# A change to a kernel

A Trainium2 kernel in Tile. Each change is traced through the code before it is run; then its result is given, and at the end why.

## The inputs

From the reference program:

~~~python
D_MODEL = 1024
BATCH = 1
SEQ = 128
DEPTH = 1
DEC_BATCH = 1
DEC_SEQ = 512
PAST_LEN = 256
GRID_W = 64
POS_BASE = 10000.0
EPS = 1e-6
HG_HEADS = 4
HG_DK = 128
HG_DV = 128
HG_WIDTH = HG_HEADS * HG_DV
HG_CHUNK = 16
SG_GROUPS = 4
SG_WIDTH = 512
SG_GROUP_DIM = SG_WIDTH // SG_GROUPS
SG_CHUNK = 128
POOL_WINDOWS = (2, 4, 8, 16)
POOL_WIDTH = 512
POOL_GROUP_DIM = POOL_WIDTH // len(POOL_WINDOWS)
N_BRANCH = 3
IN_COLS = 5 * HG_WIDTH + 2 * SG_WIDTH + POOL_WIDTH + N_BRANCH * D_MODEL
D_FF = 2816
CONV_WIDTH = 3
N_MOD = 6
kernel_name = "hybrid_hgrn2_sgmlp_pool_diffusion_step"
_drawn_inputs = setup_inputs
def setup_inputs(seed: int = 0) -> dict:
    key = jax.random.key(seed)
    ks = jax.random.split(key, 32)
    f32 = jnp.float32
    nrm = lambda k, shape, s: jax.random.normal(k, shape, f32) * s
    D = D_MODEL
    return {
        'x_prompt': nrm(ks[0], (BATCH, SEQ, D), 1.0),
        'x_sample': nrm(ks[1], (DEC_BATCH, DEC_SEQ, D), 1.0),
        'c': nrm(ks[2], (DEC_BATCH, D), 1.0),
        'state_hgrn': nrm(ks[3], (DEC_BATCH, DEPTH, 2, HG_HEADS, HG_DK, HG_DV), 0.5),
        'c_ctx': nrm(ks[4], (D,), 1.0),
        'norm_mix': 1.0 + nrm(ks[5], (DEPTH, D), 0.05),
        'norm_ffn': 1.0 + nrm(ks[6], (DEPTH, D), 0.05),
        'w_ada': nrm(ks[7], (DEPTH, D, N_MOD * D), 0.5 * D ** -0.5),
        'b_ada': nrm(ks[8], (DEPTH, N_MOD * D), 0.02),
        'w_in': nrm(ks[9], (DEPTH, D, IN_COLS), D ** -0.5),
        'lb_logits': nrm(ks[10], (DEPTH, 2, HG_WIDTH), 0.5),
        'hg_norm': 1.0 + nrm(ks[11], (DEPTH, HG_DV), 0.05),
        'w_branch_hg': nrm(ks[12], (DEPTH, HG_WIDTH, D), HG_WIDTH ** -0.5),
        'w_branch_sg': nrm(ks[13], (DEPTH, SG_WIDTH, D), SG_WIDTH ** -0.5),
        'w_branch_pool': nrm(ks[14], (DEPTH, POOL_WIDTH, D), POOL_WIDTH ** -0.5),
        'w_out': nrm(ks[15], (DEPTH, D, D), D ** -0.5),
        'sg_norm': 1.0 + nrm(ks[16], (DEPTH, SG_WIDTH), 0.05),
        'sg_w': nrm(ks[17], (DEPTH, SG_GROUPS, SG_CHUNK, SG_CHUNK), SG_CHUNK ** -0.5),
        'sg_b': 1.0 + nrm(ks[18], (DEPTH, SG_GROUPS, SG_CHUNK), 0.1),
        'pool_w': nrm(ks[19], (DEPTH, len(POOL_WINDOWS), POOL_GROUP_DIM, POOL_GROUP_DIM), POOL_GROUP_DIM ** -0.5),
        'pool_scale': 1.0 + nrm(ks[20], (DEPTH, POOL_WIDTH), 0.1),
        'ffn_up': nrm(ks[21], (DEPTH, D, 2 * D_FF), D ** -0.5),
        'ffn_conv_w': nrm(ks[22], (DEPTH, CONV_WIDTH, 2 * D_FF), CONV_WIDTH ** -0.5),
        'ffn_conv_b': nrm(ks[23], (DEPTH, 2 * D_FF), 0.02),
        'ffn_down': nrm(ks[24], (DEPTH, D_FF, D), D_FF ** -0.5),
        'final_norm': 1.0 + nrm(ks[25], (D,), 0.05),
    }
def setup_inputs(seed=0):
    import zlib
    import numpy as np
    out = dict(_drawn_inputs(seed))
    spreads = {}
    factors = {'state_hgrn': 25.202,
     'norm_ffn': 4.078,
     'hg_norm': 8.0,
     'sg_norm': 8.0,
     'sg_b': 5.271,
     'pool_scale': 4.014,
     'ffn_conv_b': 8.0}
    for name, (base, spread) in spreads.items():
        noise = np.random.default_rng([zlib.crc32(name.encode()), seed]).standard_normal(out[name].shape)
        drawn = base * np.exp(spread * noise) if base else spread * noise
        out[name] = __import__('jax').numpy.asarray(drawn.astype(out[name].dtype))
    for name, factor in factors.items():
        out[name] = (out[name] * factor).astype(out[name].dtype)
    return out
~~~

## The kernel

This version passes the check below. Parts that the changes do not touch are left out, as marked.

~~~python
from contextlib import ExitStack
import numpy as np
import concourse.bass as bass
import concourse.tile as tile
from concourse import mybir
from concourse._compat import with_exitstack
F32 = mybir.dt.float32
F32R = mybir.dt.float32r
I32 = mybir.dt.int32
AF = mybir.ActivationFunctionType
ALU = mybir.AluOpType
PSUM = bass.MemoryType.PSUM
P = 128
D = 1024
KD = D // P
TS, TP = 512, 128
T = TS + TP
NT = T // P
HALF = T // 2
GAP = 4
TF = T + GAP
H = HALF
DFF = 2816
NFF = DFF // P
HK = KD // 2
WBUFS = 9
NH = 4
# ... lines 28 to 31 left out
OFF_Q, OFF_FF, OFF_FB, OFF_ZI, OFF_ZG, OFF_ZU, OFF_ZV, OFF_ZP, OFF_GATE = (
    0, 512, 1024, 1536, 2048, 2560, 3072, 3584, 4096)
LEVELS = (1, 2, 4, 8, 16, 32, 64)
B = 32
SMALL = 5
# ... lines 37 to 50 left out
def block_kernel(ctx: ExitStack, tc, x_prompt, x_sample, state, w_ada, w_in, w_bhg, w_bsg,
# ... lines 52 to 56 left out
    def pool(stack, name, bufs=1, space=None, side="left"):
        kw = {"side": side}
        if space is not None:
            kw = {"space": space}
        return stack.enter_context(tc.tile_pool(name=name, bufs=bufs, reuse_waits="tile", **kw))
# ... lines 62 to 67 left out
    dram = ctx.enter_context(tc.tile_pool(name="dram", bufs=1, space=bass.MemoryType.DRAM))
# ... lines 69 to 99 left out
    def wraw(parts, nk, pl=None, bufs=4):
        raw = (pl or wpool).tile([P, 1024], F32, tag="raw", name="raw", bufs=bufs)
        n = sum(src.shape[-1] for _, src in parts)
        dst = raw[:, 0:nk * n].rearrange("p (a b) -> p a b", a=nk)
        for c0, src in parts:
            nc.sync.dma_start(dst[:, :, c0:c0 + src.shape[-1]], src)
        return dst
    def wpair(raw):
        nk, n = raw.shape[1:]
        return tuple(wpool.tile([P, 1024], F32R, tag="w", name=name, bufs=WBUFS)[:, 0:nk * n]
                     .rearrange("p (a b) -> p a b", a=nk) for name in ("wh", "wl"))
    def wsplit(raw):
        ws = wpair(raw)
# ... lines 113 to 116 left out
    def cols_unit(w, c0, nk=KD):
        return (w, ((c0, P),), 0, nk)
    def rows_unit(w, n, q):
        return (w, ((n * 512, 512),), 2 * q, 2)
    def unit_parts(u):
        w, spans, k0, nk = u
        at, parts = 0, []
        for c0, n in spans:
            parts.append((at, w[k0 * P:(k0 + nk) * P, c0:c0 + n].rearrange("(k p) c -> p k c", p=P)))
            at += n
        return parts
# ... lines 128 to 142 left out
    def unit(u, ahead=2):
        fetch(1)
        got, ws = fetched.pop(0)
        assert got[1:] == u[1:] and got[0] is u[0]
        fetch(ahead)
        return ws
    def mm3(out, ws, xs, first, last, more=False):
        (wh, wl), (xh, xl) = ws, xs
        nc.tensor.matmul(out, lhsT=wh, rhs=xh, start=first, stop=False, skip_group_check=more)
        nc.tensor.matmul(out, lhsT=wh, rhs=xl, start=False, stop=False, skip_group_check=more)
        nc.tensor.matmul(out, lhsT=wl, rhs=xh, start=False, stop=last, skip_group_check=more)
    now, due = [0], []
    def later(n, fn):
        at = now[0] + n
        i = sum(d <= at for d, _ in due)
        due.insert(i, (at, fn))
    def tick():
        now[0] += 1
        while due and due[0][0] <= now[0]:
            due.pop(0)[1]()
# ... lines 163 to 165 left out
    def features(ps, ws, xs, spans, nk=KD):
        for i, (a, b) in spans:
            for k in range(nk):
                mm3(ps[:, i, 0:b - a], ws(k) if callable(ws) else tuple(w[:, k, :] for w in ws),
                    tuple(x[:, k, a:b] for x in xs), k == 0, k == nk - 1)
                if k % 2 == 1:
                    tick()
    def tokens(w, n, xs, tile_, done, ahead=True):
        ws = [unit(rows_unit(w, n, q), 0) for q in range(4)]
# ... lines 175 to 210 left out
    def ada(raw, k0, ps, mixed=True):
        nk, n = raw.shape[1:]
        for k in range(nk):
            w = raw[:, k, :].rearrange("p (a g c) -> p g a c" if mixed else "p (g a c) -> p g a c", g=4, c=32)
            for g in range(4):
                tile_ = slice(32 * g, 32 * g + 32)
                nc.tensor.matmul(ps[tile_, 0:n // 4], lhsT=cs[:, k0 + k, :], rhs=w[:, g], start=(k0 + k == 0),
                                 stop=(k0 + k == KD - 1), tile_position=(0, 32 * g))
    sc1, sh1, sc2, sh2 = (keep.tile([P, KD, 2], F32, name=n) for n in ("sc1", "sh1", "sc2", "sh2"))
    b1 = keep.tile([P, 48], F32, name="b1")
    def per_feature(ps, n):
        tr = small.tile([P, 256], F32, tag="tr", name="tr", bufs=2)
        nc.vector.transpose(tr[:, 0:n * 32], ps[:, 0:n * 32])
        return tr[:, 0:n * 32].rearrange("p (a c) -> p a c", c=32)[:, :, 0:2]
    def wide(a):
        return a.rearrange("p (k v) -> p k v", v=1).to_broadcast([P, a.shape[-1], 2])
    def set_shift(sh, base, j, t):
        n = t.shape[1]
        nc.vector.tensor_tensor(sh[:, j:j + n, :], t, wide(par("b_ada", base * KD + j, n)), op=ALU.add)
    def set_scale(sc, base, gain, j, t):
        n = t.shape[1]
        jj = base * KD + j
        nc.vector.tensor_tensor(sc[:, j:j + n, :], t, wide(b1[:, jj:jj + n]), op=ALU.add)
        nc.vector.tensor_tensor(sc[:, j:j + n, :], sc[:, j:j + n, :], wide(par(gain, j, n)), op=ALU.mult)
    gscr = dram.tile([2, 2, D], F32, name="gscr")
# ... lines 236 to 241 left out
    ZS = ((0, (0, HALF)), (1, (HALF, T)))
    hx = (hpool.tile([P, KD, T], F32R, name="h1h"), hpool.tile([P, KD, T], F32R, name="h1l"))
# ... lines 244 to 246 left out
    def modulate1(k, between=lambda: None):
# ... lines 248 to 251 left out
        for v, a, b in ((0, 0, TS), (1, TS, T))[k == 0:]:
            nc.scalar.activation(full[:, a:b], xnT[:, k, a:b], AF.Identity,
                                 bias=sh1[:, k, v:v + 1], scale=sc1[:, k, v:v + 1])
        nc.scalar.activation(hx[0][:, k, :], full, AF.Copy)
        between()
        nc.vector.tensor_tensor(hx[1][:, k, :], full, hx[0][:, k, :].bitcast(F32), op=ALU.subtract)
    rs, xns, pts = {}, {}, {}
    def positions(i):
        nc.vector.tensor_tensor(xts[i][:, 0:512], xts[i][:, 0:512], pps[i][:], op=ALU.add)
        nc.vector.tensor_tensor(xts[i][:, 512:], xts[i][:, 512:], ctab[:], op=ALU.add)
    def factor(i):
# ... lines 263 to 265 left out
        rsqrt_mean(rs[i][:], ss[:], D)
    def scaled(i):
        xns[i] = spool.tile([P, D], F32, tag="xn", name="xn", bufs=3)
# ... lines 269 to 273 left out
    def transposed1(i, halves=(0, 1)):
        for hf in halves:
            copy = (nc.scalar.copy, nc.vector.tensor_copy)[hf]
            copy(xnT[:, hf * 4:hf * 4 + 4, i * P:(i + 1) * P], pts[i][hf][:])
    def conditioning():
        csig = keep.tile([P, 16], F32, name="csig")
        nc.scalar.activation(csig[:], par("c", 0, 16), AF.Sigmoid)
        nc.vector.tensor_tensor(cs[:, :, 0:2], par("c", 0, 16).rearrange("p (k v) -> p k v", v=2),
                                csig[:].rearrange("p (k v) -> p k v", v=2), op=ALU.mult)
        nc.vector.tensor_scalar(b1[:], par("b_ada", 0, 48), 1.0, None, op0=ALU.add)
    def mod1():
        for k in range(KD):
            ps = psB.tile([P, 64], F32, tag="ada", name="ps_ada", bufs=2)
            for half in range(2):
                ada(araw.pop(0), 4 * half, ps)
                if half == 1:
                    t = per_feature(ps, 2)
                    set_shift(sh1, 0, k, t[:, 0:1, :])
                    set_scale(sc1, 1, "norm_mix", k, t[:, 1:2, :])
                    if k:
                        modulate1(k)
                yield
    mods = mod1()
    with tc.manual_schedule(engines={mybir.EngineType.Activation, mybir.EngineType.DVE, mybir.EngineType.Pool}):
        nc.scalar.activation(rowsr[:], rows_[:], AF.Copy)
# ... lines 299 to 320 left out
        next(mods)
# ... lines 322 to 325 left out
        next(mods)
        transpose1(4)
        wh, wl = wpair(wzv[0])
        ws = wh, wl
        nc.scalar.activation(wh, wzv[0], AF.Copy)
# ... lines 331 to 335 left out
        next(mods)
        next(mods)
    zv_ps = {i: psA.tile([P, 512], F32, tag="zv", name=f"zv{i}", bufs=6) for i in range(5)}
    for k in range(KD):
# ... lines 340 to 349 left out
        for i in range(NT):
            tok = slice(i * P, (i + 1) * P)
            if k:
                mm3(zv_ps[i][:], tuple(x[:, k, tok] for x in hx), tuple(w[:, k % 2, :] for w in ws), False, k == KD - 1)
            elif i == 0:
                for x, w in ((0, 0), (0, 1), (1, 0)):
                    for r in range(NT):
                        nc.tensor.matmul(zv_ps[r][:], lhsT=hx[x][:, k, r * P:(r + 1) * P], rhs=ws[w][:, k % 2, :],
                                         start=(x + w == 0), stop=False)
            if i == 1:
                next(mods, None)
                next(mods, None)
    lb = keep.tile([P, 8], F32, name="lb")
    lb1 = keep.tile([P, 8], F32, name="lb1")
    tc.keep_in_program_order(nc.vector.tensor_tensor(lbe[:], par("lb", 0, 8), par("lb", 0, 8), op=ALU.subtract))
    nc.gpsimd.memset(lbr[:], float(np.e))
# ... lines 366 to 368 left out
    nc.vector.tensor_tensor(lb[:], lbe[:], lbe[:], op=ALU.subtract)
    nc.vector.tensor_scalar(lb1[:], lb[:], -1.0, 1.0, op0=ALU.mult, op1=ALU.add)
# ... lines 371 to 379 left out
    zk = pool(zst, "zk", side="right")
    def store_v(i, ps):
        vt = zk.tile([P, T], F32, tag="u", name="v", bufs=7)[:, 0:512]
        nc.scalar.activation(vt, ps, AF.Copy)
        nc.sync.dma_start(vscr[:, i, :], vt)
    zi_ps = [psA.tile([P, 512], F32, tag="zv", name="zi", bufs=6) for i in range(NT)]
    for q in range(4):
        ws = unit(rows_unit(w_in, OFF_ZI // 512, q), min(2, 3 - q))
        for k in (2 * q, 2 * q + 1):
            for i in range(NT):
                mm3(zi_ps[i][:], tuple(x[:, k, i * P:(i + 1) * P] for x in hx), tuple(w[:, k % 2, :] for w in ws),
# ... lines 391 to 395 left out
    ps_px = pool(zps, "ps_px", bufs=1, space=PSUM)
    ps_q = pool(zps, "ps_q", bufs=5, space=PSUM)
    def px_tile(name="px"):
        return ps_px.tile([P, 2, 512], F32, tag="px", name=name)
    def q_tile():
        return ps_q.tile([P, 512], F32, tag="q", name="q")[:, 0:HALF]
    def halves(ap):
        return ap.rearrange("p (h c) -> p h c", h=2)
    x11, x12, x21, x22 = (xnT[:, a:a + HK, c:c + HALF] for a in (0, HK) for c in (0, HALF))
    zq1, zq2, zt3 = (tuple(zk.tile([P, HK, HALF], F32R, name=name + part) for part in "hl")
                     for name in ("zq1", "zq2", "zt3"))
    zq4 = tuple(x[:, 0:HK, HALF:] for x in hx)
# ... lines 408 to 417 left out
    z11, z21, z22 = (tuple(x[:, a:a + HK, c:c + HALF] for x in hx) for a, c in ((0, 0), (HK, 0), (HK, HALF)))
    merged = mpool.tile([P, KD, T], F32, tag="m", name="merged")
    sgw = zk.tile([P, NH, P], F32, tag="sgw", name="sgw", bufs=1)
    nc.sync.dma_start(sgw[:], sg_wT)
    sgb = zk.tile([P, NH, P], F32, tag="sgb", name="sgb", bufs=1)
    nc.sync.dma_start(sgb[:], sg_b)
    edge = zk.tile([P, 4, 2, 8], F32, name="edge")
    nc.sync.dma_start(edge[:], edge_c)
    def branch_operand(pl, name):
        return (pl.tile([P, NH, T], F32R, tag="oh", name=name + "h", bufs=1),
                pl.tile([P, NH, T], F32R, tag="ol", name=name + "l", bufs=1))
    osg = branch_operand(zk, "osg")
    zpairs = iter([OFF_ZU, OFF_ZU + 2 * P] + [OFF_GATE + D + j * P for j in range(0, KD, 2)]
                  + [OFF_ZP + 2 * P, OFF_GATE + 2 * D, OFF_ZP]
                  + [OFF_GATE + 2 * D + j * P for j in range(2, KD, 2)])
    def pair_forms():
        c0 = next(zpairs, None)
        if c0 is None:
            yield None
        raws = [wraw(unit_parts(cols_unit(w_in, c)), KD) for c in (c0, c0 + P)]
        a11, a12, a21, a22 = (half_of(r, n) for r in raws for n in range(2))
        sm = zk.tile([P, HK * P], F32, tag="s", name="s", bufs=1)[:].rearrange("p (k c) -> p k c", k=HK)
        nc.vector.tensor_tensor(sm, a21, a22, op=ALU.add)
        nc.vector.tensor_tensor(a21, a21, a11, op=ALU.add)
        f = {}
        def put(ws, *names):
            for n, name in enumerate(names):
                f[name] = tuple(half_of(w, n) for w in ws)
        put(wsplit(raws[0]), "A11", "A12")
        nc.vector.tensor_tensor(a11, a11, sm, op=ALU.add)
        nc.vector.tensor_tensor(a12, a12, a11, op=ALU.add)
        ws = wpool.tile([P, 1024], F32R, tag="w", name="ws", bufs=WBUFS)[:].rearrange("p (k c) -> p k c", k=KD)
# ... lines 450 to 452 left out
        yield f
        put(wsplit(raws[1]), "w", "A22")
        yield f
    pending = []
    def z_pair(done, extra=()):
        f = made.pop()
        extra = list(extra) + [lambda: None] * 2
        def product(bank, what, xs, first=False):
            for k in range(HK):
                mm3(bank, tuple(w[:, k, :] for w in f[what]), tuple(x[:, k, :] for x in xs),
                    first and k == 0, k == HK - 1, not first)
                if k % 2 == 1:
                    tick()
        a, b = q_tile(), q_tile()
        product(a, "A11", z11, True)
        product(b, "A12", z21, True)
        while pending:
            pending.pop(0)()
        g0, g1 = (zk.tile([P, T], F32, tag="u", name="z", bufs=7) for _ in range(2))
        ev = [zk.tile([P, HALF], F32, tag="ev", name="ev", bufs=3)[:] for _ in range(3)]
        nc.scalar.activation(ev[0], a, AF.Copy)
        c = q_tile()
        product(c, "s", zq1, True)
        forms = pair_forms()
        nc.scalar.activation(ev[1], c, AF.Copy)
        nc.vector.tensor_tensor(g0[:, 0:HALF], b, ev[0], op=ALU.add)
        product(a, "t", zq2)
        nc.scalar.activation(ev[2], a, AF.Copy)
        following = next(forms)
        extra[0]()
        product(c, "u", z22)
        if following:
            next(forms)
            made.append(following)
        nc.vector.tensor_tensor(g0[:, HALF:], c, ev[2], op=ALU.add)
        product(a, "w", zt3)
        nc.vector.tensor_tensor(g1[:, HALF:], a, ev[1], op=ALU.add)
        done(0, g0)
        extra[1]()
        def rest():
            product(a, "A22", zq4)
            done(1, g1, a)
        pending.append(rest)
    def activated(func):
        def done(n, g, a=None):
            if n == 0:
                nc.scalar.activation(g[:], g[:], func)
            else:
                nc.scalar.activation(g[:, HALF:], g[:, HALF:], func, scale=-1.0)
                nc.scalar.activation(g[:, 0:HALF], a, func, scale=-1.0)
        return done
    def spatial(g, u):
        px = px_tile()[:].rearrange("p a (b c) -> p (a b) c", c=P)
        for i in range(NT):
            nc.tensor.matmul(px[:, i, :], lhsT=vsg[:, i, g * P:(g + 1) * P], rhs=sgw[:, g, :], start=True, stop=True)
        mix = zk.tile([P, T], F32, tag="u", name="mix", bufs=7)[:].rearrange("p (a b) -> p a b", a=NT)
        bias = sgb[:, g:g + 1, :].to_broadcast([P, NT, P])
        nc.vector.scalar_tensor_tensor(mix, px[:, 0:NT, :], par("sg_norm", g), bias, op0=ALU.mult, op1=ALU.add)
        mixf = mix.rearrange("p a b -> p (a b)")
        nc.vector.tensor_tensor(mixf, mixf, u[:], op=ALU.mult)
        split(osg[0][:, g, :], osg[1][:, g, :], mixf)
# ... lines 514 to 558 stand in the diff
            nc.tensor.matmul(px[:, h, to:to + n], lhsT=pw[:, g, :], rhs=pooled[:, z0:z0 + n], start=True, stop=True)
        nc.scalar.activation(halves(opl[0][:, g, :]), px[:, :, 0:HALF], AF.Copy, scale=par("pool_scale", g))
        nc.vector.scalar_tensor_tensor(halves(opl[1][:, g, :]), px[:, :, 0:HALF], par("pool_scale", g),
                                       halves(opl[0][:, g, :].bitcast(F32)), op0=ALU.mult, op1=ALU.subtract)
    scratch_ = []
    def pooling(g, z):
        w = WINDOWS[g]
        if not scratch_:
            a = wide_scratch("pooling")
            scratch_.extend(a[:, n * ZW:(n + 1) * ZW] for n in range(4))
        zp, *ws = scratch_[g % 2], scratch_[2], scratch_[3]
        for a, b in ((0, ZA), (ZA + TS, ZB), (ZB + TP, ZW)):
            nc.vector.memset(zp[:, a:b], 0.0)
        for sign, src, a, b in z:
            nc.scalar.activation(zp[:, a + ZA:b + ZA] if b <= TS else zp[:, a + ZB - TS:b + ZB - TS], src, AF.Copy,
                                 scale=sign)
        s = zp
        lo, hi = 0, ZW
        m = 1
        while m < w:
# ... lines 579 to 581 left out
            nc.vector.tensor_tensor(s2[:, lo:hi], s[:, lo - a:hi - a], s[:, lo + b:hi + b], op=ALU.add)
            s = s2
            m *= 2
        e = w // 2
        for r, c0 in ((0, ZA), (1, ZA + TS - e)):
            step = ZB - ZA if r == 0 else ZB + TP - ZA - TS
            a = s
            view = bass.AP(a.tensor, a.offset + c0, [list(a.ap[0]), [step, 2], [1, e]])
            nc.vector.tensor_tensor(view, view, edge[:, g:g + 1, r, 0:e].to_broadcast([P, 2, e]), op=ALU.mult)
        for z0, n in ((ZA, TS), (ZB, TP)):
            nc.vector.scalar_tensor_tensor(zp[:, z0:z0 + n], s[:, z0:z0 + n], 1.0 / w, zp[:, z0:z0 + n],
                                           op0=ALU.mult, op1=ALU.subtract)
        later(8, lambda: pool_out(g, zp))
    ready = []
    def branch_weights(w_b, j):
        raw = wraw(unit_parts(cols_unit(w_b, j * P, NH)), NH)
        both = zk.tile([P, 2 * NH, P], F32R, tag="wb", name="wb", bufs=2)
        split(both[:, 0:NH, :], both[:, NH:, :], raw)
# ... lines 600 to 606 stand in the diff
            g, m = halves(gates[n][:]), merged[:, j + n, :]
            if j + n in apart:
                for i, (a, b) in ZS:
                    ps = q_tile()
                    for k in range(NH):
                        mm3(ps, tuple(w[:, k, :] for w in ws), tuple(x[:, k, a:b] for x in o), k == 0, k == NH - 1)
                    nc.vector.tensor_tensor(halves(m)[:, i, :] if first else g[:, i, :], ps, g[:, i, :], op=ALU.mult)
            else:
                ps = px_tile()
                features(ps, ws, o, ZS, NH)
                nc.vector.tensor_tensor(halves(m) if first else g, ps[:, :, 0:HALF], g, op=ALU.mult)
            if not first:
                nc.vector.tensor_tensor(m, m, gates[n][:], op=ALU.add)
        if j == 0:
            branch_weights(w_b, 0)
        return [lambda n=n: columns(n) for n in range(2)]
    sigmoid = activated(AF.Sigmoid)
    def gate_pair(extra):
        gates = []
        def done(n, g, a=None):
            gates.append(g)
# ... lines 628 to 634 stand in the diff
    def pool_pair(g0, extra):
        def pool_done(n, g, a=None):
            parts = [(-1.0, a, 0, HALF)] if n else [(1.0, g[:, 0:HALF], 0, HALF)]
            parts += [((1.0, -1.0)[n], g[:, x:y], x, y) for x, y in ((HALF, TS), (TS, T))]
            pooling(g0 + n, parts)
        z_pair(pool_done, extra)
    pool_pair(2, extra)
# ... lines 642 to 650 stand in the diff
        extra = extra[2:]
    extra += products(KD - 2, w_bpool, opl, gates[KD - 2], False, (KD - 2,))
    while pending:
        pending.pop(0)()
    for n in range(2):
        nc.sync.dma_start(zq4[n].bitcast(F32), qscr[:, n])
    for f in extra:
        f()
    drain()
    zps.close()
    zst.close()
    ogst = ExitStack()
    og = pool(ogst, "og")
    oh = (og.tile([P, NH, T], F32R, name="ohgh"), og.tile([P, NH, T], F32R, name="ohgl"))
    hzst = ExitStack()
    hz = pool(hzst, "hz", side="right")
    hz.tile([P, 16], F32, name="space")
    hst = ExitStack()
    hp = pool(hst, "hp", side="right")
    masks = hp.tile([P, SMALL, B], I32, name="masks")
    nc.sync.dma_start(masks[:], masks_c)
    same = hp.tile([P, B], F32, name="same")
# ... lines 673 to 689 stand in the diff
        q = hz.tile([P, T], F32, tag="q", name="q", bufs=1)
        tot = hz.tile([P, 2, T], F32, tag="tot", name="tot", bufs=2)
        xk = hz.tile([P, 2, T], F32, tag="xk", name="xk", bufs=2)
# ... lines 693 to 715 stand in the diff
        sf = [hp.tile([P, P], F32, tag=f"sf{c}", name=f"sf{c}") for c in range(4)]
        sb = [hp.tile([P, P], F32, tag=f"sb{c}", name=f"sb{c}") for c in range(4)]
        nc.sync.dma_start(sf[0][:], state[0, 0, 0, h])
        nc.sync.dma_start(sb[3][:], state[0, 0, 1, h])
        xq = hp.tile([P, 2, T], F32, tag="xq", name="xq")
        nc.vector.tensor_tensor(xq[:], tot[:], q[:].rearrange("p (a t) -> p a t", a=1).to_broadcast([P, 2, T]),
                                op=ALU.mult)
        kd = hp.tile([P, T], F32, tag="kd", name="kd", bufs=2)
        nc.vector.tensor_tensor(kd[:], xk[:, 0, :], xk[:, 1, :], op=ALU.add)
        def scores(px, ck, rhs, to):
            for i in range(NT):
                for g in range(P // B):
# ... lines 728 to 739 stand in the diff
            ck = hp.tile([P, T], F32, tag="kd", name="ck", bufs=2)
            nc.scalar.activation(ck[:].rearrange("p (b s m) -> p b s m", s=2, m=m), level_view(xk, 0, T, m), AF.Copy)
            kv = level_view(xk, 0, T, m)
# ... lines 743 to 749 stand in the diff
                scores(px, ck, lambda i, g: level_view(xq, i * P + g // 2 * 2 * B, 2 * B, m),
                       lambda g: slice(g // 2 * 2 * B, (g // 2 + 1) * 2 * B))
            else:
                scores(px, ck, lambda i, g: xq[:, 1 - g // 2, i * P + (1 - g // 2) * 2 * B:i * P + (2 - g // 2) * 2 * B],
                       lambda g: slice((1 - g // 2) * 2 * B, (2 - g // 2) * 2 * B))
                nc.scalar.activation(at[:], px[:, 0:NT, :], AF.Copy)
                for g in range(P // B):
                    rows = slice(g * B, (g + 1) * B)
                    nc.scalar.activation(at[rows, :, rows], near[rows, :, :], AF.Copy)
# ... lines 759 to 765 stand in the diff
            ev, od = (bass.AP(a.tensor, a.offset + o, [list(a.ap[0]), [2, 2 * x]]) for o in (0, 1))
            nc.vector.tensor_tensor(t2[:, 0:2 * x], ev, od, op=ALU.mult)
            tot = t2
# ... lines 769 to 783 stand in the diff
                for c in range(3):
                    nc.vector.scalar_tensor_tensor(sf[c + 1][:], sf[c][:], tot[:, NT + c:NT + c + 1], pu[:, c, :],
                                                   op0=ALU.mult, op1=ALU.add)
            else:
                for c in (3, 2, 1):
                    nc.vector.scalar_tensor_tensor(sb[c - 1][:], sb[c][:], tot[:, c:c + 1], pu[:, c - 1, :],
                                                   op0=ALU.mult, op1=ALU.add)
            ns = hp.tile([P, P], F32, tag="ns", name="ns", bufs=2)
            nc.scalar.activation(ns[:], pu[:, 3, :], AF.Copy)
            nc.sync.dma_start(new_state[0, 0, d, h], ns[:])
        yield 3
        po = aux_tile("o")
        for i in range(NT):
            tok = slice(i * P, (i + 1) * P)
            nc.tensor.matmul(po[:, i, :], lhsT=at[:, i, :], rhs=v[:, i, hv], start=True, stop=(i == 4))
            if i < 4:
                nc.tensor.matmul(po[:, i, :], lhsT=xq[:, 1, tok], rhs=sf[i][:], start=False, stop=False)
                nc.tensor.matmul(po[:, i, :], lhsT=xq[:, 0, tok], rhs=sb[i][:], start=False, stop=True)
        o = hp.tile([P, NT, P], F32, tag="kd", name="o", padded_shape=[P, NT, P], bufs=2)
# ... lines 803 to 807 left out
        nc.vector.tensor_tensor(o[:], po[:, 0:NT, :],
                                rs[:].rearrange("p (i a) -> p i a", a=1).to_broadcast([P, NT, P]), op=ALU.mult)
        yield 6
        pt = aux_tile("ot")
        for i in range(NT):
            nc.tensor.transpose(pt[:, i, :], o[:, i, :], ident[:])
        og_ = hp.tile([P, T], F32, tag="kd", name="og_", bufs=2)
        nc.vector.scalar_tensor_tensor(og_[:].rearrange("p (i t) -> p i t", i=NT), pt[:, 0:NT, :],
                                       par("hg_norm"), gz[:].rearrange("p (i t) -> p i t", i=NT),
                                       op0=ALU.mult, op1=ALU.mult)
        split(oh[0][:, h, :], oh[1][:, h, :], og_[:])
    ready = []
    LEVEL_TICKS = (3, 3, 3, 3, 2, 2, 2)
    def all_heads():
        for h in range(NH):
            while len(ready) <= h:
                yield 1
            yield from head(h, *ready[h])
    steps = all_heads()
    def step():
        n = next(steps, None)
        if n is not None:
            later(n, step)
    step()
    for h in range(NH):
        ready.append(head_inputs(h))
    gates = []
    for tag in ("tot", "xk"):
        g = hz.tile([P, 2, T], F32, tag=tag, name="hgate2", bufs=2)
        gates += [g[:, 0, :], g[:, 1, :]]
    gates += [hz.tile([P, T], F32, tag=tag, name="hgate", bufs=b)[:]
              for tag, b in (("gz", 2), ("sig", 2), ("sig", 2), ("q", 1))]
    mst = ExitStack()
    for n, (what, j) in enumerate(HG_ORDER):
        if n == 6:
            drain()
# ... lines 844 to 856 stand in the diff
    ogst.close()
    h1st.close()
    bst = ExitStack()
    bp = pool(bst, "bp")
    hfp = pool(bst, "hfp")
    b12st = ExitStack()
    b12p = pool(b12st, "b12p")
    gst = ExitStack()
    gp = pool(gst, "gp", side="right")
    gate = load_gate(gp, 0)
    x2 = mpool.tile([P, NT, D], F32, tag="m", name="x2")
    nc.sync.dma_start(x2[:, 0:4, :], xscr[:].rearrange("(i p) d -> p i d", p=P))
    nc.sync.dma_start(x2[:, 4, :], x_prompt[0])
    x2scr = dram.tile([P, NT, D], F32, name="x2scr")
    def quarter(pl, name):
        return tuple(pl.tile([P, HK, H], F32R, tag="bf", name=name + part, bufs=6) for part in "hl")
    b11, b21, b22 = (quarter(bp, name) for name in ("b11", "b21", "b22"))
    b12 = tuple(b12p.tile([P, HK, H], F32R, name="b12" + part) for part in "hl")
# ... lines 875 to 877 left out
    def residual(i, n, ps, t):
        sl = slice(n * 512, (n + 1) * 512)
        nc.vector.tensor_tensor(t, ps, gate[:, i // 4, sl], op=ALU.mult)
        nc.vector.tensor_tensor(x2[:, i, sl], x2[:, i, sl], t, op=ALU.add)
    first_half = keep.tile([P, 2, NT], F32, name="first_half")
    def squares(i, n, sq, r):
# ... lines 884 to 886 left out
        if n == 0:
            nc.gpsimd.tensor_scalar(fh, ss[:], 1.0 / D, EPS, op0=ALU.mult, op1=ALU.add)
            return None
        rs = small.tile([P, 1], F32, name="rs")
        rsqrt_mean(rs[:], ss[:], D, fh)
        return rs
    def project(i, n, ps):
        residual(i, n, ps, hz.tile([P, T], F32, tag="gz", name="rt", bufs=2)[:, 0:512])
        xn = hz.tile([P, 2, T], F32, tag="tot", name="xn2", bufs=2)[:].rearrange("p a b -> p (a b)")[:, 0:D]
# ... lines 896 to 901 left out
        next(steps, None)
        rs = squares(i, n, xn[:, 0:512], 0)
        next(steps, None)
# ... lines 905 to 907 left out
        next(steps, None)
# ... lines 909 to 917 left out
    def transposed(i):
        pt = [up_tile().rearrange("p (k t) -> p k t", k=HK) for hf in range(2)]
        for k in range(KD):
            nc.tensor.transpose(pt[k // HK][:, k % HK, :], xns[i][:, k * P:(k + 1) * P], ident[:])
# ... lines 922 to 924 left out
        for c, op in ((sc2, ALU.mult), (sh2, ALU.add)):
            nc.vector.tensor_tensor(x[:, 0:HK, :], pt[0] if op == ALU.mult else x[:, 0:HK, :],
                                    c[:, 0:HK, vv:vv + 1].to_broadcast([P, HK, P]), op=op)
        for k in range(HK, KD):
            nc.scalar.activation(x[:, k, :], pt[1][:, k - HK, :], AF.Identity, bias=sh2[:, k, vv:vv + 1],
                                 scale=sc2[:, k, vv:vv + 1])
            if k == 5:
                yield
        parts = []
        if t0 < H:
            c = slice(t0, min(t1, H))
            parts += [(b, c, h2[:, k:k + HK, c]) for k, b in ((0, b11), (HK, b21))]
        if t1 > H:
            c = slice(max(t0, H), t1)
            parts += [(b, slice(c.start - H, c.stop - H), h2[:, k:k + HK, c]) for k, b in ((0, b12), (HK, b22))]
        for (hi, lo), c, src in parts:
            nc.scalar.activation(hi[:, :, c], src, AF.Copy)
        yield
        for (hi, lo), c, src in parts:
            nc.vector.tensor_tensor(lo[:, :, c], src, hi[:, :, c].bitcast(F32), op=ALU.subtract)
        yield
    pst = ExitStack()
    ps_f = pool(pst, "ps_f", bufs=8, space=PSUM)
# ... lines 948 to 950 left out
    def up_raw(p, s):
        return wraw(unit_parts(cols_unit(ffn_up, (p + s * NFF) * P)), KD)
    def sums(p):
        s = hz.tile([P, T], F32, tag="q", name="s", bufs=1)[:, 0:512].rearrange("p (k c) -> p k c", k=HK)
        a21, a22 = (half_of(raws[p, 1], n) for n in range(2))
        nc.vector.tensor_tensor(s, a21, a22, op=ALU.add)
        nc.vector.tensor_tensor(a21, a21, half_of(raws[p, 0], 0), op=ALU.add)
        forms[p, "sum"] = s
    def sums2(p):
        a11, a12 = (half_of(raws[p, 0], n) for n in range(2))
        nc.vector.tensor_tensor(a11, a11, forms[p, "sum"], op=ALU.add)
        nc.vector.tensor_tensor(a12, a12, a11, op=ALU.add)
    def high(p, what, src, room=None):
        room = room or wpair(src)
        if len(src.shape) == 3 and src.shape[1] == HK:
            hi, lo = room[0][:, 0:HK, :], room[0][:, HK:KD, :]
        else:
            hi, lo = room
        nc.scalar.activation(hi, src, AF.Copy)
# ... lines 970 to 978 left out
    def first_unit(p):
        raws[p, 0] = up_raw(p, 0)
        if p == 0:
            room = tuple(hz.tile([P, 2, T], F32, tag="xk", name="w2", bufs=2)[:].rearrange("p a b -> p (a b)")
                         [:, 0:D].bitcast(F32R).rearrange("p (k c) -> p k c", k=KD) for _ in range(2))
            high(p, "A1", raws[p, 0], room)
            low(p, "A1")
        else:
            hi = one_form()[0]
            nc.scalar.activation(hi, raws[p, 0], AF.Copy)
            los = [hz.tile([P, T], F32, tag="sig", name="w2", bufs=2)[:, 0:512].bitcast(F32R)
                   .rearrange("p (k c) -> p k c", k=HK) for _ in range(2)]
# ... lines 991 to 993 left out
    def product(p, what, bank, xs, first=False):
        if what[0:2] == "A1":
            hi, lo = forms[p, "A1"][0:2]
            n = int(what[2])
            ws = (half_of(hi, n), lo[n] if isinstance(lo, list) else half_of(lo, n))
        elif what == "s":
# ... lines 1000 to 1002 left out
        for k in range(HK):
            mm3(bank[:, 0:H], tuple(w[:, k, :] for w in ws), tuple(x[:, k, :] for x in xs),
                first and k == 0, k == HK - 1, not first)
# ... lines 1006 to 1012 left out
    def evacuate(p, n, bank):
        nc.scalar.activation(evs[p][:, n, :], bank[:, 0:H], AF.Copy)
    def pieces(u, half):
        if half == 0:
            return [(u[:, 0:H], slice(0, H))]
        return [(u[:, H:TS], slice(0, TS - H)), (u[:, TS + GAP:TF], slice(TS - H, H))]
    def add_to(u, half, bank, ev):
        for to, c in pieces(u, half):
            nc.vector.tensor_tensor(to, bank[:, c], ev[:, c], op=ALU.add)
    def conv_weight(p, s, r):
        return nconv[:, 3 * p + r:3 * p + r + 1] if s and p >= PLAIN else par("conv_w", 3 * (p + s * NFF) + r)
    def conv_first(p, s, tag):
# ... lines 1025 to 1027 left out
        nc.scalar.activation(accs[p, s][:], us[p][:, s, :], AF.Identity, bias=par("conv_b", jj), scale=w)
    def conv_rest(p, s):
        w0, w2 = (conv_weight(p, s, r) for r in (0, 2))
        acc, u = accs[p, s], us[p][:, s, :]
        for w, o, x in ((w0, acc[:, 1:TF], u[:, 0:TF - 1]), (w2, acc[:, 0:TF - 1], u[:, 1:TF])):
            nc.vector.scalar_tensor_tensor(o, x, w, o, op0=ALU.mult, op1=ALU.add)
# ... lines 1034 to 1037 left out
    f11, f12, f21, f22 = (h2[:, a:a + HK, c:c + H] for a in (0, HK) for c in (0, H))
    def input_sums(n, a, b):
# ... lines 1040 to 1042 left out
        elif n == 1:
            nc.vector.tensor_tensor(x12, x22, x12, op=ALU.subtract)
        elif n == 2:
# ... lines 1046 to 1056 left out
    q1, q2, t3, q4 = (tuple(tp.tile([P, HK, H], F32R, name=name + part) for part in "hl")
# ... lines 1058 to 1060 left out
    def parts_of(p, what, n):
        hi, lo = forms[p, what][0:2]
        return half_of(hi, n), lo[n] if isinstance(lo, list) else half_of(lo, n)
    def plain(p, s, half):
        bank = up_tile()
        for n, xs in enumerate(((b11, b21), (b12, b22))[half]):
            ws = parts_of(p, ("A1", "A2")[s], n)
            for k in range(HK):
                mm3(bank[:, 0:H], tuple(w[:, k, :] for w in ws), tuple(x[:, k, :] for x in xs),
                    n + k == 0, n + k == HK)
        def copy():
            for to, c in pieces(us[p][:, s, :], half):
                nc.scalar.activation(to, bank[:, c], AF.Copy)
# ... lines 1074 to 1076 left out
    for p in range(PLAIN):
        us[p] = hz.tile([P, 2, TF], F32, tag="tot", name="u", bufs=2)
# ... lines 1079 to 1085 left out
    next(steps)
    high(1, "A2", raws[1, 1])
    next(steps)
# ... lines 1089 to 1091 left out
    next(steps)
# ... lines 1093 to 1096 left out
    copies.append(plain(1, 1, 0))
# ... lines 1098 to 1137 left out
    def down(i, n, k, ws, piece=None):
        t0 = i * P
        for c, ps in pss[i] if piece is None else [pss[i][piece]]:
# ... lines 1141 to 1155 left out
            evs[p] = hz.tile([P, 4, H], F32, tag="xk", name="ev", bufs=2)
# ... lines 1157 to 1169 left out
            us[p] = hz.tile([P, 2, TF], F32, tag="tot", name="u", bufs=2)
            if seeded:
                evs[p] = hz.tile([P, 4, H], F32, tag="xk", name="ev", bufs=2)
# ... lines 1173 to 1247 left out
        nc.scalar.activation(h0, h0, AF.Copy, scale=rs[:])
# ... lines 1249 to 1253 left out
    for at, (n, k) in enumerate(order):
# ... lines 1255 to 1297 left out
def constants():
# ... lines 1299 to 1311 left out
    near = np.arange(B)
    masks = np.zeros((P, SMALL, B), np.int32)
# ... lines 1314 to 1324 left out
def layout(i):
# ... lines 1326 to 1340 left out
    gate_b = i["b_ada"][0].reshape(6, 4, 1, 256)[[2, 5]]
# ... lines 1342 to 1362 left out
~~~

## The check

Each version is built for the chip and then run in the instruction-level simulator with its race detector on. The run must end, and the outputs must be finite and agree with the reference within bounds. A version can fail by a data race, a semaphore race, a deadlock, NaN or inf, wrong values, a read of memory that it has not written, or a refusal by the build. The simulator fills memory that was never written with NaN and refuses most reads of bytes that still belong to an earlier tile. Tile gives a tile its slot at its first write; tiles of one tag take their slots in the order in which the code first writes them, while other ready work may be reordered; a deadlock over slots is found when the kernel is built. The race detector takes semaphore waits and drains, with what follows from them, as order. Queue order serves between TensorE's matmuls and transposes, except in the row-tile case below; on another engine it does not order a compute instruction's write after an earlier compute instruction's read, whatever the distance. It also counts as data races, when nothing orders them, two engines on one PSUM bank and 32-partition quadrant, reads included; two matmuls from different row tiles of one tiling mode into one bank and quadrant; and two Pool instructions in which different Q7 cores both read or both write the same 16 partitions, the cores being counted from each operand's start partition. A wait on an engine's compute instruction covers its earlier compute instructions. Most reads of SBUF or PSUM bytes last written under another tensor's name are refused, padding included.

## Change 1, to the kernel above

~~~diff
--- before.py
+++ after.py
@@ -514,45 +514,12 @@
     forms = pair_forms()
     made = [next(forms)]
     next(forms)
-    ada_plan = [(m, k) for m in (2, 5, 3, 4) for k in range(KD)]
-    ada_raws = []
-    def fetch_ada(n):
-        while ada_plan and len(ada_raws) < n:
-            m, k = ada_plan.pop(0)
-            ada_raws.append(wraw(unit_parts((w_ada, ((m * D, D),), k, 1)), 1, zk, 2))
-    gb = []
-    def ada_gate(n, ps):
-        g = zk.tile([P, HK * P], F32, tag="s", name="g", bufs=1)[:, 0:256]
-        if n == 0:
-            gb.append(zk.tile([P, NH, P], F32, tag="sgb", name="gb", bufs=1)[:].rearrange("p (n a) b -> p n (a b)", n=2))
-            nc.sync.dma_start(gb[0], gate_b)
-        nc.vector.tensor_tensor(g, ps, gb[0][:, n, :], op=ALU.add)
-        for q in range(4):
-            nc.sync.dma_start(gscr[n, :, q * 256:(q + 1) * 256], g[32 * q:32 * q + 2, :])
-    def ada_rest():
-        for m in (2, 5, 3, 4):
-            ps = ps_px.tile([P, 256], F32, tag="ada", name="ada")[:]
-            for k in range(KD):
-                fetch_ada(1)
-                ada(ada_raws.pop(0), k, ps, m in (3, 4))
-                fetch_ada(2)
-                if k == KD - 1:
-                    if m in (2, 5):
-                        ada_gate(m // 3, ps)
-                    elif m == 3:
-                        set_shift(sh2, 3, 0, per_feature(ps, KD))
-                    else:
-                        set_scale(sc2, 4, "norm_ffn", 0, per_feature(ps, KD))
-                if k % 2 == 1:
-                    yield
-    rest = ada_rest()
-    idle = [lambda: next(rest)]
     gelu = activated(AF.Gelu_apprx_tanh)
     for g0 in (0, 2):
         def gelu_done(n, u, a=None, g0=g0):
             gelu(n, u, a)
             later(6, lambda: spatial(g0 + n, u))
-        z_pair(gelu_done, idle if g0 else ())
+        z_pair(gelu_done)
     def pool_out(g, pooled):
         px = px_tile()
         for h, to, z0, n in ((0, 0, ZA, HALF), (1, 0, ZA + HALF, TS - HALF), (1, TS - HALF, ZB, TP)):
@@ -600,7 +567,6 @@
         ready.append((both[:, 0:NH, :], both[:, NH:, :]))
     def products(j, w_b, o, gates, first, apart=()):
         def columns(n):
-            next(rest, None)
             if j + n + 1 < KD:
                 branch_weights(w_b, j + n + 1)
             ws = ready.pop(0)
@@ -628,7 +594,7 @@
             sigmoid(n, g, a)
         z_pair(done, extra)
         return gates
-    extra = idle
+    extra = []
     for j in range(0, KD, 2):
         gates = gate_pair(extra)
         extra = products(j, w_bsg, osg, gates, True)
@@ -642,9 +608,9 @@
     opl = branch_operand(zk, "opl")
     pw = zk.tile([P, NH, P], F32, tag="sgw", name="pw", bufs=1)
     nc.sync.dma_start(pw[:], pool_w)
-    gates = {0: gate_pair(idle)}
-    pool_pair(0, idle)
-    extra = list(idle)
+    gates = {0: gate_pair([])}
+    pool_pair(0, [])
+    extra = [lambda: None]
     for j in range(2, KD, 2):
         extra += products(j - 2, w_bpool, opl, gates[j - 2], False, (KD - 2,))
         gates[j] = gate_pair(extra[:2])
@@ -673,17 +639,55 @@
     nc.sync.dma_start(same[:], same_c)
     v = hp.tile([P, NT, 512], F32, name="v")
     pst = ExitStack()
-    ps_aux = pool(pst, "ps_aux", bufs=2, space=PSUM)
-    ps_mm = pool(pst, "ps_mm", bufs=2, space=PSUM)
-    def mm_tile(name="mm"):
-        return ps_mm.tile([P, 2, 512], F32, tag="mm", name=name)
+    ps_aux = pool(pst, "ps_aux", bufs=1, space=PSUM)
+    ps_near = pool(pst, "ps_near", bufs=2, space=PSUM)
+    ps_ada = pool(pst, "ps_ada", bufs=1, space=PSUM)
+    ps_mm = pool(pst, "ps_mm", bufs=3, space=PSUM)
+    def near_tile(name, n=4, c=P):
+        return ps_near.tile([P, 512], F32, tag="near", name=name)[:, 0:n * c].rearrange("p (n c) -> p n c", n=n)
     def aux_tile(name="aux"):
         return ps_aux.tile([P, 8, P], F32, tag="aux", name=name)
-    def z_cols(c0):
-        ws = unit(cols_unit(w_in, c0))
-        ps = mm_tile()
-        features(ps, ws, hx, ZS)
-        return ps
+    def by_halves(u, xs, done):
+        ws = unit(u)
+        for a, b in (z for _, z in ZS):
+            ps = ps_mm.tile([P, 512], F32, tag="mm", name="mm")[:, 0:HALF]
+            for k in range(u[3]):
+                mm3(ps, tuple(w[:, k, :] for w in ws), tuple(x[:, k, a:b] for x in xs), k == 0, k == u[3] - 1)
+                if k % 2 == 1:
+                    tick()
+            done(slice(a, b), ps)
+    def z_cols(c0, done):
+        by_halves(cols_unit(w_in, c0), hx, done)
+    ada_plan = [(m, k) for m in (2, 5, 3, 4) for k in range(KD)]
+    ada_raws = []
+    gb = hp.tile([P, 2, 256], F32, name="gb")
+    nc.sync.dma_start(gb[:], gate_b)
+    def fetch_ada(n):
+        while ada_plan and len(ada_raws) < n:
+            m, k = ada_plan.pop(0)
+            ada_raws.append(wraw(unit_parts((w_ada, ((m * D, D),), k, 1)), 1, hp, 2))
+    def ada_gate(n, ps):
+        g = hp.tile([P, 256], F32, tag="ag", name="g", bufs=1)
+        nc.vector.tensor_tensor(g[:], ps, gb[:, n, :], op=ALU.add)
+        for q in range(4):
+            nc.sync.dma_start(gscr[n, :, q * 256:(q + 1) * 256], g[32 * q:32 * q + 2, :])
+    def ada_rest():
+        for m in (2, 5, 3, 4):
+            ps = ps_ada.tile([P, 512], F32, tag="ada", name="ada")[:, 0:256]
+            for k in range(KD):
+                fetch_ada(1)
+                ada(ada_raws.pop(0), k, ps, m in (3, 4))
+                fetch_ada(2)
+                if k == KD - 1:
+                    if m in (2, 5):
+                        ada_gate(m // 3, ps)
+                    elif m == 3:
+                        set_shift(sh2, 3, 0, per_feature(ps, KD))
+                    else:
+                        set_scale(sc2, 4, "norm_ffn", 0, per_feature(ps, KD))
+                yield
+    rest = ada_rest()
+    fetch_ada(2)
     def flat(t):
         return t[:].rearrange("p a b -> p (a b)")
     def head_inputs(h):
@@ -693,23 +697,29 @@
         gz = hz.tile([P, T], F32, tag="gz", name="gz", bufs=2)
         def sig():
             return hz.tile([P, T], F32, tag="sig", name="sig", bufs=2)
-        def forget(ps, d):
+        def forget(c0, d):
             at = slice(d * NH + h, d * NH + h + 1)
-            for to, sign, bias in ((tot[:, 1 - d, :], 1.0, lb[:, at]), (xk[:, d, :], -1.0, 0.0)):
-                sg = sig()
-                nc.scalar.activation(halves(sg[:]), ps[:, :, 0:HALF], AF.Sigmoid, scale=sign)
-                nc.scalar.activation(to, sg[:], AF.Identity, scale=lb1[:, at], bias=bias)
-        def silu(ps, dst, scale):
+            sgs = [sig() for _ in range(2)]
+            to = (tot[:, 1 - d, :], 1.0, lb[:, at]), (xk[:, d, :], -1.0, 0.0)
+            def done(t, ps):
+                for sg, (x, sign, bias) in zip(sgs, to):
+                    nc.scalar.activation(sg[:, t], ps, AF.Sigmoid, scale=sign)
+                if t.stop == T:
+                    for sg, (x, sign, bias) in zip(sgs, to):
+                        nc.scalar.activation(x, sg[:], AF.Identity, scale=lb1[:, at], bias=bias)
+            z_cols(c0, done)
+        def silu(c0, dst, scale):
             sg = sig()
-            nc.scalar.activation(halves(sg[:]), ps[:, :, 0:HALF], AF.Sigmoid)
-            nc.vector.scalar_tensor_tensor(halves(dst[:]), ps[:, :, 0:HALF], scale, halves(sg[:]),
-                                           op0=ALU.mult, op1=ALU.mult)
-        silu(z_cols(OFF_Q + h * P), q, float(P) ** -0.5)
+            def done(t, ps):
+                nc.scalar.activation(sg[:, t], ps, AF.Sigmoid)
+                nc.vector.scalar_tensor_tensor(dst[:, t], ps, scale, sg[:, t], op0=ALU.mult, op1=ALU.mult)
+            z_cols(c0, done)
+        silu(OFF_Q + h * P, q, float(P) ** -0.5)
         if h == 0:
             nc.sync.dma_start(v[:], vscr[:])
-        forget(z_cols(OFF_FF + h * P), 0)
-        forget(z_cols(OFF_FB + h * P), 1)
-        silu(z_cols(OFF_ZG + h * P), gz, 1.0)
+        forget(OFF_FF + h * P, 0)
+        forget(OFF_FB + h * P, 1)
+        silu(OFF_ZG + h * P, gz, 1.0)
         return q, tot, xk, gz
     def head(h, q, tot, xk, gz):
         hv = slice(h * P, (h + 1) * P)
@@ -728,12 +738,13 @@
                     rows = slice(g * B, (g + 1) * B)
                     nc.tensor.matmul(px[rows, i, to(g)], lhsT=ck[:, i * P + g * B:i * P + (g + 1) * B], rhs=rhs(i, g),
                                      start=True, stop=True, tile_position=(0, g * B))
+            next(rest)
         near = hp.tile([P, NT, B], F32, tag="near", name="near")
         at = hp.tile([P, NT, P], F32, tag="at", name="at")
         yield 3
-        px = aux_tile("scores")
+        px = near_tile("scores", NT, B)
         scores(px, kd, lambda i, g: q[:, i * P + g * B:i * P + (g + 1) * B], lambda g: slice(0, B))
-        nc.vector.tensor_tensor(near[:], px[:, 0:NT, 0:B],
+        nc.vector.tensor_tensor(near[:], px,
                                 same[:].rearrange("p (a t) -> p a t", a=1).to_broadcast([P, NT, B]), op=ALU.mult)
         x = T
         for n, m in enumerate(LEVELS):
@@ -743,7 +754,7 @@
             nc.vector.tensor_tensor(kv, kv, sibling_view(tot, x + 1, -(x + 1), x, T, m), op=ALU.mult)
             yield LEVEL_TICKS[n]
             if n < SMALL:
-                px = aux_tile("scores")
+                px = near_tile("scores", NT, B)
                 scores(px, ck, lambda i, g: level_view(xq, i * P + g * B, B, m), lambda g: slice(0, B))
             elif m == B:
                 px = aux_tile("scores")
@@ -759,7 +770,7 @@
             qv = level_view(xq, 0, T, m)
             nc.vector.tensor_tensor(qv, qv, sibling_view(tot, 1, x - 1, x, T, m), op=ALU.mult)
             if n < SMALL:
-                nc.vector.copy_predicated(near[:], masks[:, n:n + 1, :].to_broadcast([P, NT, B]), px[:, 0:NT, 0:B])
+                nc.vector.copy_predicated(near[:], masks[:, n:n + 1, :].to_broadcast([P, NT, B]), px)
             x //= 2
             t2 = hp.tile([P, T >> (n % 2)], F32, tag=f"tot{n % 2}", name="tot2")
             a = tot[:]
@@ -769,15 +780,15 @@
         yield 2
         kts = []
         for d, chunks in enumerate(((0, 1, 2, 4), (1, 2, 3, 4))):
-            px = aux_tile("kt")
+            px = near_tile("kt")
             for n, c in enumerate(chunks):
                 nc.tensor.transpose(px[:, n, :], xk[:, d, c * P:(c + 1) * P], ident[:])
             k = hp.tile([P, 4, P], F32, tag="kt", name="kt", bufs=2)
-            nc.scalar.activation(k[:], px[:, 0:4, :], AF.Copy)
+            nc.scalar.activation(k[:], px, AF.Copy)
             kts.append((chunks, k))
         yield 2
         for d, (chunks, k) in enumerate(kts):
-            pu = aux_tile("upd")
+            pu = near_tile("upd")
             for n, c in enumerate(chunks):
                 nc.tensor.matmul(pu[:, n, :], lhsT=k[:, n, :], rhs=v[:, c, hv], start=True, stop=True)
             if d == 0:
@@ -844,13 +855,12 @@
             hst.close()
             mg = pool(mst, "mg", side="right")
             mx = (mg.tile([P, KD, T], F32R, name="mh"), mg.tile([P, KD, T], F32R, name="ml"))
+        g = gates[j]
         if what == "g":
-            ps = z_cols(OFF_GATE + j * P)
-            nc.scalar.activation(halves(gates[j]), ps[:, :, 0:HALF], AF.Sigmoid)
+            z_cols(OFF_GATE + j * P, lambda t, ps: nc.scalar.activation(g[:, t], ps, AF.Sigmoid))
         else:
-            ps, g = mm_tile(), gates[j]
-            features(ps, unit(cols_unit(w_bhg, j * P, NH)), oh, ZS, NH)
-            nc.vector.tensor_tensor(halves(g), ps[:, :, 0:HALF], halves(g), op=ALU.mult)
+            by_halves(cols_unit(w_bhg, j * P, NH), oh,
+                      lambda t, ps: nc.vector.tensor_tensor(g[:, t], ps, g[:, t], op=ALU.mult))
             nc.vector.tensor_tensor(merged[:, j, :], merged[:, j, :], g, op=ALU.add)
             split(mx[0][:, j, :], mx[1][:, j, :], merged[:, j, :])
     pst.close()
~~~

### Trace

1. The hunks, in order.
 - Z phase: `ada_rest`, `ada_gate`, `idle` leave. With them go the `zk` `raw` pair, the gate bias in tag `sgb`, the `g` tile in tag `s` and the `ada` tile of `ps_px`.
 - `products`: `next(rest, None)` goes. `extra = idle` becomes `[]`, and `list(idle)` becomes `[lambda: None]`.
 - PSUM pools of the head phase become `ps_aux` 1, `ps_near` 2, `ps_ada` 1, `ps_mm` 3. `by_halves` is new. The ada block returns with its tiles in `hp`.
 - `forget` and `silu` take a column and work by halves.
 - `scores` ends in `next(rest)`. Small scores, `kt` and `upd` move to `near_tile`.
 - The `HG_ORDER` loop uses `by_halves`.

2. PSUM. `ps_aux` is `[P, 8, P]` fp32, 4096 bytes, two banks, one buffer. `ps_near` is two banks, `ps_ada` one, `ps_mm` three. 2+2+1+3 = 8, exactly the eight banks of the Trainium skill's PSUM page. The z-phase pools close first at `zps.close()`. Fits.

3. Does `rest` run dry? It yields after every k: 4 m × 8 k = 32 yields. Per head `scores` is called once for the near block and once per level: five with `n < SMALL`, one at m = 32, one in the `else` at m = 64. That is 8, over four heads 32. Call 8 finishes m = 2, call 16 m = 5, call 24 m = 3, call 32 m = 4 and pauses at the last yield. No StopIteration arises, and no work remains before `drain()` at n == 6 and `hst.close()`. The counts match.

4. Do ada accumulations survive the interleaving? The group opens with `start=(k0 + k == 0)` and stays open over the next seven `scores` calls, whose matmuls all have `start=True`. By the PSUM page a start clears bits over its own bank and quadrants. Ada has its own bank, so no other group clears it. The four column tiles g write separate quadrants, all in row tile 0. The next m takes the single slot after DVE has read the old tile in `ada_gate` or `per_feature`, both earlier in the code.

5. Ada operands. `wraw(..., 1, hp, 2)` gives `[P, 1, 1024]`, so n = 1024 and the output is 256 columns, as the `[:, 0:256]` slice has. `gb` is `[P, 2, 256]`, the shape of the old view, filled by one DMA before any read. `g` is written on all 128 partitions before its rows `32q` to `32q+1` go to `gscr`. The reader `load_gate` comes later, after the loop, and `gscr` is a tile, so the dependency is tracked. `per_feature` reads `ps[:, 0:256]`, wholly written.

6. Slots of `raw` in `hp`. Two are fetched ahead. Call 1 pops raw 0, issues its matmuls, then `fetch_ada(2)` fetches raw 2 into slot 0, waiting on matmuls already issued. Call 31 fetches nothing because the plan is empty; call 32 pops the last. No fetch waits on a later matmul.

7. `aux` with one buffer. m = 32 takes the tile, m = 64 writes the other columns of the same `px`, and `at` reads it. Then `po` takes it and is read into `o`; then `pt`, read into `og_`. Each last read precedes the next first write in the code. Between m = 32 and 64 there is no other aux tile, and heads run one after another. Closed by `yield from head(h, *ready[h])`.

8. `near` slots. Each score tile is read by `near[:]` or `copy_predicated` before the next call. `kt` d = 0 and 1 are read by their ACT copies; `pu` d = 0 and 1 by the state updates and `ns`. The view for scores is 5 × 32 = 160 columns, and `scores` writes each quadrant's rows for all five i. Reads are `px` `[P, 5, 32]`, all written. `kt` and `upd` are 4 × 128 = 512 columns, one bank.

9. `q` has one buffer: does writing it after half a product invert the order? Take head inputs at tick 0. Head 0 starts at tick 33, and its near scores, the last printed read of `q`, come at 36. Head 1's `q` is written after tick 36, since `tick()` precedes `done`. The printed yields of a head sum to 3+18+2+2+3+6 = 34, so head 1 starts at 67 and reads `q` at 70. Head 2's `q` now gets its first write after tick 68, where the earlier form wrote after 72. So the new tile's first write stands in the code before the old tile's last read.

10. Does that make a cycle? The DVE write of q(2) needs the slot of q(1), held until the score matmuls of tick 70. Those need `kd`, written at tick 67, and a `near` slot freed by head 0's reads, earlier still. On TensorE what stands between is half 1, k = 0 to 3, in a second `mm` slot, which needs nothing from the q(2) write. Even with DVE and TensorE each in code order, the matmuls run, q(1) is released and DVE goes on. The reads of q(1) name their own tile, so they do not see q(2). For head 3, first write after 100, read at 104, the same shape. It costs a wait only.

11. `sig`, behind that wait. `silu` holds one slot; `forget` takes the other and then silu's. That write comes after tick 76, later than tick 70, so it closes too. In `forget` both `sgs` are written by halves, and the Identity pass runs at `t.stop == T`, when both halves (0 to 320, 320 to 640) are there. No other printed `sig` user runs in the ticks between.

12. `tot`, `xk`, `gz` have two buffers: head 2's `tot` is written after tick 80 and head 0 ended at 67. `HG_ORDER` is left out, so the first gate's tile is unknown. A gate in `q` or `gz` at n = 0 would be written after tick 132, before head 3's `q` read at 138 or head 2's `gz` read at 135. Those reads feed on head work, not on the gate, so the argument of step 10 holds.

13. `mm` slots: each half's `ps` is read by its `done` at once; ACT and DVE may read PSUM. Half 1 uses another bank. In the gate loop `g = gates[j]` is bound before lambdas that are called at once. `u[3]` is 8 or 4, and `ws` keeps both halves' weights.

14. Z phase. `z_pair` pads `extra` with two no-ops, so `[]` is legal. `[lambda: None]` plus two columns is three; two are taken and one stays, the old cadence. No printed line still uses `idle` or `mm_tile`.

15. SBUF. `hp` grows by 8192 + 2048 + 1024 = 11264 bytes. Printed tiles alive with it: merged 20480, `hx` 40960, `wpool` 53248, `oh` 20480, `hz` 33344, `hp` 37504; with the growth 217280. That is over the SBUF page's rough 208 KiB, 212992. Against it, the passing z phase: merged, `hx` and `wpool` 114688, plus `zk` (u 17920, sgw and sgb 4096, edge 256, operands 20480, zq1/zq2/zt3 30720, s 2048, ev 3840, wb 8192, raw 8192) 95744, is 210432. `tr` 2048, `cs` 1024 and the identity pass 212992, before `vsg` (10240, home left out). So the passing kernel is itself past that figure, and it cannot be the bound here; the 224 KiB is 229376. The full total cannot be formed, so some risk stays.

16. Weighing. No race, cycle or unwritten read follows from the printed lines. The riskiest new access is the early first write of `q`, closed by the score matmuls depending only on `kd` and earlier work. A refusal for space is the main remaining doubt. The forecast is that it passes.

Verdict before the run: it passes the check (chance of passing: 75 in 100).

### Result

The version passed the check. It also gave the right result on a Trainium2 chip.

## Why change 1 passed

A near version read memory that it had not written, or went out of bounds:

~~~text
RuntimeError: Attempt to read data for sbuf tensor oplh_2221 (id: 259) accessed memory that's potentially conflicting with
  - osgh_1029 (line 427, id: 121)
~~~

From that version to this one:

~~~diff
--- before.py
+++ after.py
@@ -611,5 +611,5 @@
     gates = {0: gate_pair([])}
     pool_pair(0, [])
-    extra = []
+    extra = [lambda: None]
     for j in range(2, KD, 2):
         extra += products(j - 2, w_bpool, opl, gates[j - 2], False, (KD - 2,))
~~~

The place that could most easily have broken is when the pool branch first reads `opl`. `columns` reads all four groups, `x[:, k, a:b] for x in o`, and each group is written by its own `pool_out`, which `later(8, ...)` delays by eight ticks.

Group 1 comes last. `pool_pair(0, [])` leaves its half in `pending`, and the next `z_pair`, inside `gate_pair(extra[:2])` at j = 2, runs it after products `A11` and `A12`. Each product ticks twice. From `pooling(1)` on, `s`, `t`, `u` and `w` give 2 + 2 + 2 + 2 = 8 ticks, so `pool_out(1)` is issued on the last tick of `w`. `extra[1]()` follows `done(0, g0)`, just late enough; `extra[0]()` stands after `t`, at tick four.

`extra = [lambda: None]` puts a no-op first and column 0 second. With `extra = []`, column 0 was `extra[0]` and read group 1 before its write. `branch_operand` gives the high parts of `osg` and `opl` one tag with `bufs=1`, and the low parts another, so those bytes still belonged to `osg`: the message names `oplh_2221` against `osgh_1029`. The message does not name the group; group 1 is likely. The rule, from the stated check and the message, is that most reads of bytes still owned by an earlier tile are refused, this matmul operand's among them.

The trace in hindsight. One step is false. Step 10 calls head 3 "the same shape" as head 2, but it is not: head 3's `q` gets its first write after tick 100, while head 2 starts only at tick 101 and writes `xq` and `kd` there on DVE. In code order on DVE that write of `q` would wait for the score matmuls of tick 104, which need a `kd` written later on the same engine. This does not deadlock only because Tile may reorder other ready work, which the step did not use. Step 14 touched the deciding line, "two are taken and one stays, the old cadence", but never counted the eight ticks between `pooling(1)` and the first read of `opl`, so the real risk was not closed. Step 16 instead ranked the early write of `q` riskiest. The counts of step 9 hold on recount (first write after tick 68, read of the older tile at 70), but the closure by `kd` and earlier work holds for head 2 only.

The result settles step 15's open space total, which rested on left-out tiles, and step 12's doubt about the left-out `HG_ORDER`: neither stops the build or the run. Recounted, the 32 `next(rest)` calls and the eight PSUM banks agree with the code.

To carry over. When a change replaces fillers in a list of callbacks interleaved with tick-delayed work, count the ticks from the last delayed write to the first callback that reads it, since an empty-looking entry may supply the needed delay.
